# A change to a kernel

A Trainium2 kernel in raw Bass. Each change is traced through the code before it is run; then its result is given, and at the end why.

## The inputs

From the reference program:

~~~python
D_MODEL = 1024
BATCH = 1
SEQ = 1024
DEPTH = 1
PLE_DIM = 256
GRID_W = 64
H_DIFF = 4
DH_DIFF = 64
DV_DIFF = 2 * DH_DIFF
H_NA = 8
DH_NA = 64
WIN_R = 8
WIN_C = 16
N_BUCKETS = 32
MAX_DIST = 128
Q_BLOCK = 128
W_A = H_DIFF * DV_DIFF
W_B = H_NA * DH_NA
D_MIX = W_A + W_B
SPLITS = (
    2 * H_DIFF * DH_DIFF,
    2 * H_DIFF * DH_DIFF,
    W_A,
    W_A,
    W_B,
    W_B,
    W_B,
    W_B,
)
D_IN = sum(SPLITS)
EPS = 1e-6
NEG = -1e30
_first_inputs = first_inputs
_narrow_inputs = first_inputs
DEPTH_2 = 2
SSM_GROUP = 16
N_GROUPS = D_MODEL // SSM_GROUP
SSM_STATE = 64
DT_MIN = 1e-3
DT_MAX = 1e-1
N_HEADS = 8
QK_NOPE = 128
QK_ROPE = 64
V_HEAD = 128
Q_LORA = 384
KV_LORA = 256
ROPE_THETA = 10000.0
SM_SCALE = (QK_NOPE + QK_ROPE) ** -0.5
NEG_INF = -1e30
D_FF = 4 * D_MODEL
N_A_LAYERS = DEPTH_2 // 2
N_B_LAYERS = DEPTH_2 - N_A_LAYERS
DN_ALPHA = (2 * DEPTH_2) ** 0.25
DN_BETA = (8 * DEPTH_2) ** -0.25
LN_EPS = 1e-5
RMS_EPS = 1e-6
_drawn_inputs = setup_inputs
def setup_inputs(seed=0):
    out = dict(first_inputs(seed))
    for name, value in second_inputs(seed + 1).items():
        if name != "x":
            out[name + "_2"] = value
    return out
def setup_inputs(seed=0):
    import zlib
    import numpy as np
    out = dict(_drawn_inputs(seed))
    spreads = {}
    factors = {'ssm_lam_re_2': 8.0,
     'ssm_lam_im_2': 2.829,
     'ssm_log_dt_2': 2.872,
     'ssm_b_re_2': 3.937,
     'ssm_b_im_2': 3.941,
     'ssm_c_re_2': 4.003,
     'ssm_c_im_2': 3.935,
     'kv_norm_g_2': 8.0,
     'q_norm_g_2': 8.0}
    for name, (base, spread) in spreads.items():
        noise = np.random.default_rng([zlib.crc32(name.encode()), seed]).standard_normal(out[name].shape)
        drawn = base * np.exp(spread * noise) if base else spread * noise
        out[name] = __import__('jax').numpy.asarray(drawn.astype(out[name].dtype))
    for name, factor in factors.items():
        out[name] = (out[name] * factor).astype(out[name].dtype)
    return out
~~~

## The kernel

This version passes the check below. Parts that the changes do not touch are left out, as marked.

~~~python
from contextlib import ExitStack
import numpy as np
import concourse.bass as bass
from concourse import mybir
F32 = mybir.dt.float32
F32R = mybir.dt.float32r
I32 = mybir.dt.int32
ALU = mybir.AluOpType
ACT = mybir.ActivationFunctionType
AX_X = mybir.AxisListType.X
P = 128
SEQ = 1024
D = 1024
NT = SEQ // P
KT = D // P
HALF = 512
CH = 256
# ... lines 18 to 25 left out
PLE = 256
N_GROUPS, GCH, NST = 64, 16, 64
PAIRS = N_GROUPS // 2
# ... lines 29 to 48 left out
    def at(self, *idx):
        return Pair(self.hi[idx], self.lo[idx])
def f32(ap):
    return ap.bitcast(F32)
def mm3(nc, out, a, b, start, stop):
    nc.tensor.matmul(out, a.hi, b.hi, start=start, stop=False)
    nc.tensor.matmul(out, a.hi, b.lo, start=False, stop=False)
    return nc.tensor.matmul(out, a.lo, b.hi, start=False, stop=stop)
def stay_awake(nc, chip, bank, count, col=0):
# ... lines 58 to 62 left out
        self.ps = ctx.enter_context(nc.psum_tensor("banks", [P, 8, HALF], F32))
# ... lines 64 to 68 left out
    def at(self, name, kb, shape, dt=F32):
        self.count += 1
        return self.nc.alloc_sbuf_tensor_at(f"{name}_{self.count}", shape, dt, offset=int(BASE + kb * KB))
# ... lines 72 to 86 left out
class RowNorm:
    def __init__(self, nc, chip, tag, gain, shift, x, dst=None, banks=(4, 5, 6, 7)):
        self.nc, self.chip, self.x, self.dst, self.banks = nc, chip, x, dst, banks
# ... lines 90 to 101 left out
    def load(self, sp):
        for dst, src in zip((self.gtile, self.btile), self.params):
            sp.dma_start(dst[:, :], row_bcast(src)).then_inc(self.landed, 16)
    def centre(self, dve, j, src=None):
        v, x = self.nc.vector, self.x
        src = x[:, j, :] if src is None else src
# ... lines 108 to 111 left out
        for h in range(2):
            v.bn_stats(self.st[:, j % 2, h, :], src[:, h * HALF:(h + 1) * HALF]).then_inc(self.stat, 1)
# ... lines 114 to 143 left out
    def bank(self, j, q):
# ... lines 145 to 171 left out
class Stream:
    def __init__(self, nc, chip, ctx, tag, kb, kt, cols, sources, per=1):
# ... lines 174 to 177 left out
        self.bufs = [chip.pair(f"{tag}_buf{b}", at, [P, kt, cols]) if not isinstance(at, tuple) else
                     Pair(*(chip.at(f"{tag}_buf{b}_{part}", kb, [P, kt, cols], F32R) for part, kb in zip(("hi", "lo"), at)))
                     for b, at in enumerate(bufs)]
        self.held = chip.held
        self.landed, self.hi, self.split = sems(nc, ctx, tag, "landed hi split")
        self.begun = False
    def load(self, eng, n, first=False):
        if not first:
            eng.wait_ge(self.split, n)
        for dst, src in self.sources(self.raw, n):
            eng.dma_start(dst, src).then_inc(self.landed, 16)
# ... lines 189 to 193 left out
    def first_hi(self, act):
        act.wait_ge(self.landed, 16 * self.per)
        self.nc.scalar.activation(self.bufs[0].hi[:, :, :], self.raw[:, :, :], ACT.Copy).then_inc(self.hi, 1)
# ... lines 197 to 200 left out
    def do_split(self, pool, n, b, done=None):
# ... lines 202 to 209 left out
        for k in range(0, self.kt, per):
            hi, lo, raw = (t[:, k:k + per, :] for t in (buf.hi, buf.lo, self.raw))
            ins = nc.gpsimd.tensor_tensor(lo, raw, f32(hi), ALU.subtract)
        ins.then_inc(self.split, 1)
# ... lines 214 to 219 left out
class InPlaceStream:
# ... lines 221 to 223 left out
        self.bufs = [chip.pair(f"{tag}_buf{b}", kb, [P, kt, cols]) for b, kb in enumerate(kbs)]
        self.raws = [chip.at(f"{tag}_raw{b}", kb + size, [P, kt, cols]) for b, kb in enumerate(kbs)]
        self.landed, self.hi, self.split = sems(nc, None, tag, "landed hi split")
        self.begun = False
    def load(self, eng, n, first=False):
        if not first:
            eng.wait_ge(self.landed, 16 * self.per * n)
        for dst, src in self.sources(self.raws[n % 2], n):
            eng.dma_start(dst, src).then_inc(self.landed, 16)
    def first_hi(self, act):
        act.wait_ge(self.landed, 16 * self.per)
        self.nc.scalar.activation(self.bufs[0].hi[:, :, :], self.raws[0][:, :, :], ACT.Copy).then_inc(self.hi, 1)
# ... lines 236 to 245 left out
class Mixers:
    LOWS = (-14, 72, 88)
    def __init__(self, nc, chip, io):
        self.nc, self.chip, self.io = nc, chip, io
        at = chip.at
        self.xt = chip.pair("xt", 0, [P, KT, SEQ])
# ... lines 252 to 258 left out
        self.at = at("probsT", 120, [P, 2, SEQ])
# ... lines 260 to 272 left out
        small = at("mixsmall", 207.25, [P, 64])
        cols = iter(range(64))
        def take(shape):
            n = int(np.prod(shape))
            first = [next(cols) for _ in range(n)][0]
            t = small[:, first:first + n]
# ... lines 279 to 297 left out
UNITS = [(kind, n) for n in range(4) for kind in "DN"]
# ... lines 299 to 304 left out
def stage_mixers(nc, chip, io, ws, x1, x_rows):
# ... lines 306 to 334 left out
    def banked(cs, c):
        part = sorted(x % 3 for x in cs).index(c % 3)
        return chip.ps[:, 6, part * CH:(part + 1) * CH]
# ... lines 338 to 352 left out
    with ExitStack() as ctx:
# ... lines 354 to 358 left out
        (s_xs, s_xe, s_xp, s_xn, s_xt, s_xh, s_xl) = sems(nc, ctx, "mxn", "xs xe xp xn xt xh xl")
# ... lines 360 to 457 left out
        def _(pool):
            def split(piece):
                c, k = piece // 4, 2 * (piece % 4)
                w, src = m.w[c % 3], m.raw[c % 3][:, k:k + 2, :]
                pool.wait_ge(s_win[c % 3][piece % 4], 32 * (c // 3 + 1))
                if c:
                    nc.gpsimd.tensor_copy(w.hi[:, k:k + 2, :], src).then_inc(s_whi, 1)
                pool.wait_ge(s_whi, piece + 1)
                nc.gpsimd.tensor_tensor(w.lo[:, k:k + 2, :], src, f32(w.hi[:, k:k + 2, :]), ALU.subtract).then_inc(s_split, 1)
# ... lines 467 to 472 left out
            def head_roots(a):
# ... lines 474 to 476 left out
                nc.gpsimd.tensor_tensor(m.rq[:, a % 2, :], m.ss4[:, a % 2, :], chip.neghalf[:, 0:1].to_broadcast([P, 4]),
# ... lines 478 to 486 left out
            def gate(u, q):
# ... lines 488 to 490 left out
                if UNITS[u][0] == "D":
                    last.then_inc(s_gm, 1)
                    pool.wait_ge(s_gm, u + q + 1)
                    last = nc.gpsimd.tensor_tensor(zz, zz, m.gsub[:, :].unsqueeze(1).to_broadcast([P, 4, P]), ALU.mult)
                last.then_inc(s_gate, 1)
            def grid_bias(n, e):
# ... lines 497 to 501 left out
                nc.gpsimd.tensor_tensor(ev, ev, m.colmask[:, :].unsqueeze(1).to_broadcast([P, 14, GRID_W]),
# ... lines 503 to 569 left out
        def _(pe):
# ... lines 571 to 582 left out
            def project(r, ks=range(KT)):
# ... lines 584 to 591 left out
                else:
                    out, rows = chip.ps[:, 6, 0:CH], lambda cs, k: chunk_rows(cs[0], k)
                for k in ks:
                    last = mm3(nc, out, m.xt.at(slice(None), k, slice(j * P, j * P + P)), rows(cs, k), k == 0, k == KT - 1)
# ... lines 596 to 633 left out
            def transposes(g):
# ... lines 635 to 654 left out
                for bank, n, src in blocks:
                    last = nc.tensor.transpose(chip.ps[:, bank, n * P:(n + 1) * P], src, chip.ident[:, :])
# ... lines 657 to 677 left out
            def out_transposes(u, q):
# ... lines 679 to 686 left out
                for n in range(4):
                    src = m.yu[:, 4 * q + n, :] if UNITS[u][0] == "D" else m.vz[:, u % 2, 4 * q + n, P:2 * P]
                    last = nc.tensor.transpose(chip.ps[:, gate_bank(u), n * P:(n + 1) * P], src, chip.ident[:, :])
# ... lines 690 to 696 left out
            def begin_output(j):
# ... lines 698 to 701 left out
                for i, k in enumerate(column_block(u) for u in range(NU - 1)):
                    mm3(nc, chip.ps[:, j, 0:CH], m.yt.at(slice(None), k, slice(j * P, j * P + P)),
                        ws.bufs[0].at(slice(None), k, slice(None)), i == 0, False)
# ... lines 705 to 775 left out
        def _(act):
# ... lines 777 to 786 left out
            def norm_hi(j):
                for h in range(2):
                    act.wait_ge(s_xt, 2 * j + h + 1)
                    nc.scalar.activation(m.xt.hi[:, 4 * h:4 * h + 4, j * P:(j + 1) * P],
                                         chip.ps[:, 2 * (j % 2) + h, :].rearrange("p (k c) -> p k c", k=4),
                                         ACT.Copy).then_inc(s_xh, 1)
            def taken(r):
                cs, j = ROUNDS[r]
                act.wait_ge(s_p, r + 1)
                for c in sorted(cs):
                    src = banked(cs, c) if len(cs) == 2 else chip.ps[:, 6, 0:CH]
                    (values_taken if c % 2 else heads_taken)(c // 2, j, src)
            def values_taken(u, j, src):
# ... lines 800 to 808 left out
                nc.scalar.activation(m.vz[:, u % 2, j, :], src, ACT.Copy).then_inc(s_pe, 1)
            def heads_taken(u, j, src):
# ... lines 811 to 813 left out
                nc.scalar.activation(m.sq[:, a % 2, :, 0:DH], src.rearrange("p (h d) -> p h d", d=DH), ACT.Square,
# ... lines 815 to 819 left out
                nc.scalar.activation(head_rows(u, j), src, ACT.Copy).then_inc(s_pe, 1)
# ... lines 821 to 940 left out
        def _(dve):
# ... lines 942 to 945 left out
            def norm_lo(j):
                for h in range(2):
                    dve.wait_ge(s_xh, 2 * j + h + 1)
                    hi, lo = (t[:, 4 * h:4 * h + 4, j * P:(j + 1) * P] for t in (m.xt.hi, m.xt.lo))
# ... lines 950 to 959 left out
            def head_scale(a):
# ... lines 961 to 963 left out
                nc.vector.tensor_tensor(t, t, m.rq[:, a % 2, :].unsqueeze(2).to_broadcast([P, 4, DH]), ALU.mult).then_inc(s_qn, 1)
# ... lines 965 to 1147 left out
def product_stream(nc, chip, tag, w, raw, order, first, second, third):
    w_v = w.rearrange("(k p) n -> p k n", p=P)
    size = 4 * KT * CH // KB
    ws = Stream(nc, chip, None, tag + "w", (raw, first, second, third), KT, CH,
                lambda raw, n: [(raw[:, :, :], w_v[:, :, order[n] * CH:(order[n] + 1) * CH])])
    both, bufs = [], []
    for part in range(2):
        a, c = (at[part] if isinstance(at, tuple) else at + size * part for at in (first, third))
        low, last = min(a, c), abs(a - c) // size
        span = chip.at(f"{tag}w_span{part}", low, [P, last + 1, KT, CH], F32R)
        both.append(span[:, 0:last + 1:last, :, :].rearrange("p a k n -> p k a n"))
        bufs.append([span[:, (at - low) // size, :, :] for at in (a, c)])
    ws.bufs[0], ws.bufs[2] = (Pair(bufs[0][n], bufs[1][n]) for n in range(2))
# ... lines 1161 to 1168 left out
class Product:
    CHUNKS = D // CH
    WIDE = 2
    def __init__(self, nc, chip, tag, ws, rows, x, x_scale, norm, ready):
        self.nc, self.chip, self.ws, self.rows, self.x, self.x_scale, self.norm = nc, chip, ws, rows, x, x_scale, norm
# ... lines 1174 to 1184 left out
    def tile(self, out, n, b, j):
        for k in range(KT):
            last = mm3(self.nc, out, self.rows.at(slice(None), k, slice(j * P, j * P + P)),
                       self.ws.bufs[b].at(slice(None), k, slice(None)), k == 0, k == KT - 1)
        return last
    def step(self, j, k):
        return mm3(self.nc, self.chip.ps[:, j, 0:CH], self.rows.at(slice(None), k, slice(j * P, j * P + P)),
                   self.ws.bufs[0].at(slice(None), k, slice(None)), k == 0, k == KT - 1)
# ... lines 1193 to 1198 left out
    def pe(self, pe):
        ps, norm = self.chip.ps, self.norm
        for n in range(2):
            pe.wait_ge(self.ws.split, n + 1)
            for j in range(NT):
# ... lines 1204 to 1209 left out
                else:
                    self.tile(ps[:, j, 0:CH], n, n, j).then_inc(self.mm, 1)
        pe.wait_ge(self.ws.split, 4)
        for j in range(NT):
            pe.wait_ge(self.added, NT + j + 1 if j < 4 else self.narrow + j - 3)
            out = ps[:, j % 4, :].rearrange("p (a n) -> p a n", a=2)
            for k in range(KT):
                last = mm3(self.nc, out, self.rows.at(slice(None), k, slice(j * P, j * P + P)),
# ... lines 1218 to 1233 left out
    def dve(self, dve, between=None):
        def add(u, cols, bank):
            dve.wait_ge(self.mm, u + 1)
            xx = self.x[:, u % NT, cols]
            self.nc.vector.scalar_tensor_tensor(xx, xx, self.x_scale, bank, ALU.mult, ALU.add).then_inc(self.added, 1)
        for u in range(self.narrow):
            n, j = u // NT, u % NT
            add(u, slice(n * CH, (n + 1) * CH), self.chip.ps[:, j, 0:CH])
# ... lines 1242 to 1251 left out
def embedding_stream(nc, chip, io):
# ... lines 1253 to 1255 left out
    return InPlaceStream(nc, chip, "gew", (120, 140), KT + KP, CH,
                         lambda raw, n: [(raw[:, 0:KT, :], wg[:, :, n * CH:(n + 1) * CH]),
                                         (raw[:, KT:KT + KP, :], wp[:, :, n * CH:(n + 1) * CH])], per=2)
S5_PB = 4
class S5:
    def __init__(self, chip):
        self.chip = chip
        at = chip.at
        self.rot = [at(f"rot{c}", 160 + 16 * c, [P, PAIRS, NCHK]) for c in range(2)]
        self.ap = [at(f"a_powers{c}", 192 + 1.125 * c, [P, PAIRS, CL + 1]) for c in range(2)]
        self.apr = [at(f"a_powers_back{c}", 194.25 + c, [P, PAIRS, CL]) for c in range(2)]
        self.bb = [at(f"b_bar{c}", 196.25 + 2 * c, [P, PAIRS, GCH]) for c in range(2)]
        self.c = [at(f"c{c}", 200.25 + 2 * c, [P, PAIRS, GCH]) for c in range(2)]
# ... lines 1269 to 1274 stand in the diff
        self.lam_n = [at(f"lam_nat{c}", 136 + c / 2, [PAIRS, P]) for c in range(2)]
        self.ldt = at("log_dt", 137, [P, N_GROUPS])
        self.small = [at(f"brief{n}", 138 + 0.125 * n, [P, PAIRS]) for n in range(14)]
        self.early = [at(f"early{e}", -14 + 4 * e, [P, 2, S5_PB, CL, GCH]) for e in range(2)]
        self.first = at("p_first", -6, [P, S5_PB, CL, GCH])
        self.bsum = at("b_sum", -4, [P, PAIRS, GCH])
        self.ardif = at("a_difference_back", -2, [P, PAIRS, CL])
        self.csum = at("c_sum", 123.5, [P, PAIRS, GCH])
        self.pw = [at(f"pwtmp{n}", 125.5 + 2.25 * n, [P, S5_PB, CL + 1, GCH]) for n in range(3)]
        self.adif = at("a_difference", 132.25, [P, PAIRS, CL + 1])
        self.landed, self.made, kept0, kept1, self.summed, self.k = sems(chip.nc, None, "t5", "landed made kept0 kept1 summed k")
        self.kept = kept0, kept1
# ... lines 1287 to 1289 left out
        tt = self.chip.nc.gpsimd.tensor_tensor
# ... lines 1291 to 1297 left out
    def in_products(self, pool, i):
        tt, b, dst = self.chip.nc.gpsimd.tensor_tensor, self.ORDER[i], self.early[i % 2]
        rows, shape = slice(b * S5_PB, (b + 1) * S5_PB), [P, S5_PB, CL, GCH]
        if i >= 2:
            pool.wait_ge(self.kept[i % 2], 16 * (i // 2))
        pool.wait_ge(self.made, self.in_made(i - 1))
        for out, left, right in ((self.first[:, :, :, :], self.bsum, self.apr[0]), (dst[:, 1], self.bb[0], self.ardif),
                                 (dst[:, 0], self.bb[1], self.apr[1])):
            tt(out, left[:, rows, :].unsqueeze(2).to_broadcast(shape), right[:, rows, :].unsqueeze(3).to_broadcast(shape),
# ... lines 1307 to 1310 left out
    def keep(self, sp, i, io):
        sp.wait_ge(self.made, self.in_made(i))
        sp.dma_start(io["s_turns"][self.ORDER[i]], self.early[i % 2][:, :, :, :, :].rearrange(
            "p e a j c -> p (e a j c)")).then_inc(self.kept[i % 2], 16)
    def out_sums(self, pool):
        tt = self.chip.nc.gpsimd.tensor_tensor
# ... lines 1317 to 1320 left out
    def out_products(self, pool, b):
        rows, shape = slice(b * S5_PB, (b + 1) * S5_PB), [P, S5_PB, CL + 1, GCH]
        pool.wait_ge(self.summed, 3)
        for out, left, right in zip(self.pw, (self.csum, self.c[0], self.c[1]), (self.ap[0], self.adif, self.ap[1])):
            self.chip.nc.gpsimd.tensor_tensor(
                out[:, :, :, :], left[:, rows, :].unsqueeze(2).to_broadcast(shape),
                right[:, rows, :].unsqueeze(3).to_broadcast(shape), ALU.mult).then_inc(self.k, 1)
    def load(self, sp, io):
        for c, name in enumerate(("ssm_lam_re_2", "ssm_lam_im_2")):
            sp.dma_start(self.lam_n[c][:, :], io[name].rearrange("(a q) s -> a (q s)", q=2)).then_inc(self.landed, 16)
        sp.dma_start(self.ldt[:, :], row_bcast(io["ssm_log_dt_2"])).then_inc(self.landed, 16)
        for c, name in enumerate(("ssm_b_re_2", "ssm_b_im_2")):
            sp.dma_start(self.braw[c][:, :, :], io[name].rearrange("(a q) s c -> (q s) a c", q=2)).then_inc(self.landed, 16)
        for c, name in enumerate(("ssm_c_re_2", "ssm_c_im_2")):
            for h in range(2):
                sp.dma_start(self.cdup[c][:, :, h * NST:(h + 1) * NST],
# ... lines 1337 to 1342 stand in the diff
    narrow = 2 * NT
    p_rows = io["p"].rearrange("(q j) d -> q j d", j=NT)
    with ExitStack() as ctx:
        s_mm, s_ev, s_tr, s_v, s_e, s_ap, s_bb, s_cc, s_p, s_pn, s_ph, s_pl, s_t, s_hi, s_lo = sems(
            nc, ctx, "wo", "mm ev tr v e ap bb cc p pn ph pl t hi lo")
        (lr, li, dt, x1, th, q, r, s2, mag, ar, ai, cr, ci, den) = t.small
        am = t.ur
        co, s1, t0, t1 = t.co, t.s1, t.t0, t.t1
        pn = chip.at("p", 140, [P, NT // 2, PLE])
        block = ctx.enter_context(nc.Block())
        def two_tiles(z, i):
            return z[:, :, 2 * i * P:(2 * i + 2) * P].rearrange("p k (t c) -> p t k c", t=2)
        def p_bank(i):
            return chip.ps[:, (5, 6, 7, 5)[i], :].rearrange("p (t k c) -> p t k c", t=2, k=KP)
        def bank(j, h):
            return chip.ps[:, 4 + 2 * (j % 2) + h, :]
        def columns(z, j, h):
            return z[:, 4 * h:4 * h + 4, j * P:(j + 1) * P]
        @block.sync
        def _(sp):
# ... lines 1363 to 1371 left out
            then.load(sp, 0, first=True)
# ... lines 1373 to 1375 left out
        def _(pool):
# ... lines 1377 to 1383 left out
            then.do_split(pool, 0)
# ... lines 1385 to 1389 left out
        def _(pe):
            def output_rows(c, n, bank):
                for b in range(4):
                    last = nc.tensor.transpose(chip.ps[:, bank, b * P:(b + 1) * P], t.cdup[c][:, 4 * n + b, :],
                                               chip.ident[:, :])
                last.then_inc(s_tr, 1)
            def embeddings(i):
                for j in range(2):
                    for k in range(KP):
                        last = nc.tensor.transpose(p_bank(i)[:, j, k, :], pn[:, (2 * i + j) % 4, k * P:(k + 1) * P],
                                                   chip.ident[:, :])
                last.then_inc(s_pn, 1)
            def tile(out, n, b, j, blocks=range(KT)):
                for k in blocks:
# ... lines 1404 to 1409 stand in the diff
                pe.wait_ge(s_ev, narrow + j + 1)
                for h in range(2):
                    for k in range(4):
                        last = nc.tensor.transpose(bank(j, h)[:, k * P:(k + 1) * P],
                                                   x[:, j, (4 * h + k) * P:(4 * h + k + 1) * P], chip.ident[:, :])
                    last.then_inc(s_t, 1)
            for u in range(narrow):
                n, j = u // NT, u % NT
# ... lines 1418 to 1422 left out
                tile(chip.ps[:, u % 4, 0:CH], n, n, j, blocks).then_inc(s_mm, 1)
                if u == 9:
                    pe.wait_ge(t.landed, 160)
                    for c in range(2):
                        nc.tensor.transpose(chip.ps[:, 4, c * PAIRS:(c + 1) * PAIRS], t.lam_n[c][:, :],
                                            chip.ident[0:PAIRS, 0:PAIRS]).then_inc(s_tr, 1)
# ... lines 1429 to 1447 left out
            for j in range(NT):
                pe.wait_ge(s_ev, narrow + j - 3)
                out = chip.ps[:, j % 4, :].rearrange("p (a n) -> p a n", a=2)
                for k in range(KT):
                    last = mm3(nc, out, yt.at(slice(None), k, slice(j * P, j * P + P)), ws.both.at(slice(None), k),
                               k == 0, k == KT - 1)
                last.then_inc(s_mm, 1)
                if j == 1:
                    pe.wait_ge(s_pl, 4)
                    pe.wait_ge(s_cc, 8)
# ... lines 1458 to 1463 stand in the diff
                act.wait_ge(s_tr, 3 + 2 * c + n)
                src = chip.ps[:, (5, 6, 7, 4)[2 * c + n], :].rearrange("p (a q c) -> p a q c", q=2, c=GCH)
                for h in range(2):
                    rows = slice(NST * h, NST * h + NST)
                    nc.scalar.activation(t.c[c][rows, n * 16:(n + 1) * 16, :], src[rows, :, h, :], ACT.Copy).then_inc(s_cc, 1)
            def embeddings(i):
                act.wait_ge(s_pn, i + 1)
                nc.scalar.activation(two_tiles(pt.hi, i), p_bank(i), ACT.Copy).then_inc(s_ph, 1)
# ... lines 1472 to 1478 left out
            nc.scalar.activation(t.mag8[:, :], x1[:, :], ACT.Exp, scale=float(CL)).then_inc(s_e, 1)
            act.wait_ge(s_v, 13)
            nc.scalar.activation(s1[:, :], r[:, :], ACT.Sin).then_inc(s_e, 1)
# ... lines 1482 to 1487 left out
            for j in range(NT):
                for h in range(2):
                    act.wait_ge(s_t, 2 * j + h + 1)
                    nc.scalar.activation(columns(xt.hi, j, h), bank(j, h).rearrange("p (k c) -> p k c", k=4),
                                         ACT.Copy).then_inc(s_hi, 1)
        @block.vector
        def _(dve):
            tiles, lows, embedded, ticks = [0], [0], [0], [0]
            def add():
# ... lines 1497 to 1499 left out
                if u < narrow:
                    xx, by = x[:, u % NT, (u // NT) * CH:(u // NT + 1) * CH], chip.ps[:, u % 4, 0:CH]
# ... lines 1502 to 1504 left out
            def low_parts():
                j = lows[0]
                lows[0] += 1
                for h in range(2):
                    dve.wait_ge(s_hi, 2 * j + h + 1)
                    nc.vector.tensor_tensor(columns(xt.lo, j, h), bank(j, h).rearrange("p (k c) -> p k c", k=4),
                                            f32(columns(xt.hi, j, h)), ALU.subtract).then_inc(s_lo, 1)
            def embedding_low():
# ... lines 1513 to 1515 left out
                nc.vector.tensor_tensor(two_tiles(pt.lo, i), p_bank(i), f32(two_tiles(pt.hi, i)),
# ... lines 1517 to 1524 left out
            def link(ins):
                ticks[0] += 1
                ins.then_inc(s_v, 1)
                if ticks[0] % 4 == 0:
                    turn()
                dve.wait_ge(s_v, ticks[0])
            def tt(out, a, b, op):
                link(nc.vector.tensor_tensor(out, a, b, op))
# ... lines 1533 to 1543 left out
            for h in range(2):
                rows = slice(NST * h, NST * h + NST)
                link(nc.vector.tensor_copy(dt[rows, :], t.ldt[rows, :].rearrange("p (a q) -> p a q", q=2)[:, :, h]))
            link(nc.vector.tensor_copy(lr[:, :], chip.ps[:, 4, 0:PAIRS]))
            link(nc.vector.tensor_copy(li[:, :], chip.ps[:, 4, PAIRS:2 * PAIRS]))
            tt(x1[:, :], lr[:, :], dt[:, :], ALU.mult)
            tt(th[:, :], li[:, :], dt[:, :], ALU.mult)
            link(nc.vector.tensor_scalar(q[:, :], th[:, :], INV_2PI, ROUND_MAGIC, ALU.mult, ALU.add))
            link(nc.vector.tensor_scalar(q[:, :], q[:, :], -ROUND_MAGIC, None, ALU.add))
            link(nc.vector.scalar_tensor_tensor(r[:, :], q[:, :], -PI_A, th[:, :], ALU.mult, ALU.add))
            link(nc.vector.scalar_tensor_tensor(r[:, :], q[:, :], -PI_B, r[:, :], ALU.mult, ALU.add))
            link(nc.vector.scalar_tensor_tensor(r[:, :], q[:, :], -PI_C, r[:, :], ALU.mult, ALU.add))
            link(nc.vector.tensor_scalar(r[:, :], r[:, :], PI_SAFE, None, ALU.min))
            link(nc.vector.tensor_scalar(r[:, :], r[:, :], -PI_SAFE, None, ALU.max))
            dve.wait_ge(s_e, 5)
            tt(t0[:, :], s2[:, :], s2[:, :], ALU.mult)
            link(nc.vector.tensor_scalar(co[:, :], t0[:, :], -2.0, 1.0, ALU.mult, ALU.add))
            tt(ar[:, :], mag[:, :], co[:, :], ALU.mult)
            tt(ai[:, :], mag[:, :], s1[:, :], ALU.mult)
            link(nc.vector.tensor_scalar(am[:, :], ar[:, :], -1.0, None, ALU.add))
            tt(t0[:, :], lr[:, :], lr[:, :], ALU.mult)
            tt(t1[:, :], li[:, :], li[:, :], ALU.mult)
            tt(den[:, :], t0[:, :], t1[:, :], ALU.add)
            link(nc.vector.reciprocal(den[:, :], den[:, :]))
            tt(t0[:, :], am[:, :], lr[:, :], ALU.mult)
            tt(t1[:, :], ai[:, :], li[:, :], ALU.mult)
            tt(cr[:, :], t0[:, :], t1[:, :], ALU.add)
            tt(cr[:, :], cr[:, :], den[:, :], ALU.mult)
            tt(t0[:, :], ai[:, :], lr[:, :], ALU.mult)
            tt(t1[:, :], am[:, :], li[:, :], ALU.mult)
            tt(ci[:, :], t0[:, :], t1[:, :], ALU.subtract)
            tt(ci[:, :], ci[:, :], den[:, :], ALU.mult)
            link(nc.vector.memset(t.ap[0][:, :, 0:1], 1.0))
            link(nc.vector.memset(t.ap[1][:, :, 0:1], 0.0))
            link(nc.vector.tensor_copy(t.ap[0][:, :, 1:2], ar[:, :].unsqueeze(2)))
            link(nc.vector.tensor_copy(t.ap[1][:, :, 1:2], ai[:, :].unsqueeze(2)))
            for w in (1, 2, 4):
                by = [z[:, :, w:w + 1].to_broadcast([P, PAIRS, w]) for z in t.ap]
                cmul([z[:, :, w + 1:2 * w + 1] for z in t.ap], [z[:, :, 1:w + 1] for z in t.ap], by,
                     t.bt[0][:, :, 0:w], t.bt[1][:, :, 0:w])
            dve.sem_inc(s_ap, 1)
            coef = [z[:, :].unsqueeze(2).to_broadcast([P, PAIRS, GCH]) for z in (cr, ci)]
            cmul([z[:, :, :] for z in t.bb], coef, [z[:, :, :] for z in t.braw], t.bt[0][:, :, :], t.bt[1][:, :, :])
            dve.sem_inc(s_bb, 1)
            while lows[0] < NT:
# ... lines 1589 to 1607 stand in the diff
        square()
    link(nc.vector.memset(t.rot[0][:, :, 0:1], 1.0))
    link(nc.vector.memset(t.rot[1][:, :, 0:1], 0.0))
    for k in range(7):
        n = 1 << k
        pairs = min(PAIRS, 512 // n)
        for a in range(0, PAIRS, pairs):
            some = slice(a, a + pairs)
# ... lines 1616 to 1625 stand in the diff
            square()
def stage_gated_embedding(nc, chip, io, ws, xt, pt, x, t):
    KP = PLE // P
    chunks = D // CH
    with ExitStack() as ctx:
        s_mm, s_sig, s_pr, s_ev, s_rot = sems(nc, ctx, "ge", "mm sig pr ev rot")
        sig = chip.at("gate", 96, [P, 2, CH])
        tmp = [chip.at(f"rot_tmp{n}", 98 + 2 * n, [P, 512]) for n in range(2)]
# ... lines 1634 to 1650 left out
            t.out_products(pool, 0)
        @block.tensor
        def _(pe):
            for n in range(chunks):
                pe.wait_ge(ws.split, n + 1)
                for j in range(NT):
                    u = n * NT + j
                    if u >= 4:
# ... lines 1659 to 1664 stand in the diff
            pe.wait_ge(s_ev, chunks * NT - 3)
            stay_awake(nc, chip, 0, 9)
        @block.scalar
        def _(act):
            for u in range(chunks * NT):
                act.wait_ge(s_mm, u + 1)
                if u >= 2:
                    act.wait_ge(s_pr, u - 1)
                nc.scalar.activation(sig[:, u % 2, :], chip.ps[:, 2 * (u % 4), 0:CH], ACT.Sigmoid).then_inc(s_sig, 1)
        @block.vector
        def _(dve):
            tiles, calls = [0], [0]
            def gated():
# ... lines 1678 to 1680 left out
                nc.vector.tensor_tensor(sig[:, u % 2, :], sig[:, u % 2, :], chip.ps[:, 2 * (u % 4) + 1, 0:CH],
                                        ALU.mult).then_inc(s_ev, 1)
                dve.wait_ge(s_ev, u + 1)
                xx = x[:, u % NT, (u // NT) * CH:(u // NT + 1) * CH]
# ... lines 1685 to 1689 left out
            rotations(nc, dve, t, tmp, s_rot, between)
            while tiles[0] < chunks * NT:
                gated()
def stage_s5(nc, chip, io, t, x, y, then):
    NB, PB, GB = 8, S5_PB, 8
    n1 = CL + 1
    with ExitStack() as ctx:
        (s_z, s_q, p0_in, p1_in, s_dec, s_pt, s_ptc, s_kt, s_ke, s_tm, s_xb, s_ut, s_uc, s_s, s_h, s_hw, s_y, s_g, s_bb, s_sc,
         s_sr) = sems(nc, ctx, "s5", "z q p0 p1 dec pt ptc kt ke tm xb ut uc s h hw y g bb sc sr")
# ... lines 1699 to 1706 left out
        pt = [chip.at(f"pt{c}", 134.5 + 2 * c, [P, PB, P]) for c in range(2)]
# ... lines 1708 to 1713 left out
        def pairs(z, b):
            return z[:, b * PB:(b + 1) * PB, :]
        @block.sync
        def _(sp):
# ... lines 1718 to 1721 left out
            for kept in t.kept:
                sp.wait_ge(kept, 48)
# ... lines 1724 to 1726 left out
            for b in range(NB):
# ... lines 1728 to 1735 left out
                if b == NB - 2:
                    sp.wait_ge(s_h, 2 * (NB // 2))
                    then.load_ahead(sp)
        @block.gpsimd
        def _(pool):
# ... lines 1741 to 1767 left out
            then.split_ahead(pool, (s_h, 2 * NB))
        @block.tensor
        def _(pe):
# ... lines 1771 to 1778 left out
            def in_matrix(b):
# ... lines 1780 to 1785 left out
                src = t.early[b] if b < 2 else p[b % 2]
                for c in range(2):
                    for a in range(PB):
                        last = nc.tensor.transpose(chip.ps[:, (4 if b else 0) + c, a * P:(a + 1) * P],
                                                   src[:, c, a, :, :].rearrange("p j c -> p (j c)"), chip.ident[:, :])
                last.then_inc(s_pt, 1)
            def chunk_states(b):
# ... lines 1793 to 1796 left out
                for c in range(2):
                    for gg in range(GB):
                        a, h = gg // 2, gg % 2
                        last = nc.tensor.matmul(chip.ps[NST * h:NST * h + NST, 6 + c, a * P:(a + 1) * P],
                                                pt[c][:, a, NST * h:NST * h + NST], u[b % 3][:, gg, :],
# ... lines 1802 to 1863 left out
        def _(act):
# ... lines 1865 to 1877 left out
            def in_matrix_out(b):
# ... lines 1879 to 1881 left out
                for c in range(2):
                    nc.scalar.activation(pt[c][:, :, :].rearrange("p a n -> p (a n)"), chip.ps[:, (4 if b else 0) + c, :],
                                         ACT.Copy).then_inc(s_ptc, 1)
            def in_columns(b):
                if b >= 2:
                    act.wait_ge(s_kt, b - 1)
                for c in range(2):
                    nc.scalar.activation(bbs[b % 2][c][:, :, :], pairs(t.bb[c], b), ACT.Copy,
                                         scale=(1.0, -1.0)[c]).then_inc(s_bb, 1)
            def decays(b):
                if b >= 2:
                    act.wait_ge(s_sc, 2 * b - 2)
                nc.scalar.activation(decay[b % 2][:, :, 1:NCHK], t.mag8[:, b * PB:(b + 1) * PB].unsqueeze(2).to_broadcast(
# ... lines 1895 to 1934 left out
        def _(dve):
            S = [chip.ps[:, 6 + c, :].rearrange("p (a n) -> p a n", a=PB) for c in range(2)]
            tt = nc.vector.tensor_tensor
            def by_rotation(b, m, at, kept, turns):
                r0, r1 = (pairs(z, b)[:, :, 0:m] for z in t.rot)
                (w0, w1), (x0, x1) = ([z[:, :, 0:m] for z in kept], [z[:, :, 0:m] for z in S])
# ... lines 1941 to 1969 left out
            nc.vector.tensor_tensor(diag[:, :, :], chip.ident[0:GCH, 0:GCH].unsqueeze(1).to_broadcast([GCH, N_GROUPS, GCH]),
                                    t.d[:, :].unsqueeze(2).to_broadcast([GCH, N_GROUPS, GCH]), ALU.mult).then_inc(s_z, 1)
# ... lines 1972 to 1981 left out
class GatedStream(Stream):
# ... lines 1983 to 1988 left out
    def load_ahead(self, sp):
        for dst, src in self.sources(self.ahead, 0):
            sp.dma_start(dst, src).then_inc(self.landed, 16)
    def split_ahead(self, pool, done):
        buf = self.bufs[0]
# ... lines 1994 to 1999 left out
def stage_glu(nc, block, chip, ws, y, yt, gt, then):
    with ExitStack() as ctx:
# ... lines 2002 to 2012 left out
        def _(sp):
# ... lines 2014 to 2017 left out
            then.load(sp, 0, first=True)
        @block.gpsimd
        def _(pool):
            ws.split_all(pool, KT, s_mm, 2)
            then.do_split(pool, 0, 0, (s_mm, 2 * KT - 2))
        @block.tensor
        def _(pe):
            def turn(n):
                k, h, bank = quad(n)
                if n >= 4:
                    pe.wait_ge(s_tlo, n - 3)
                for j in range(4):
                    last = nc.tensor.transpose(chip.ps[:, bank, j * P:(j + 1) * P],
                                               y[:, 4 * h + j, k * P:(k + 1) * P], chip.ident[:, :])
                last.then_inc(s_t, 1)
            def step(b, u, h, part, k):
                return mm3(nc, chip.ps[:, 2 * u + part, :], ws.bufs[b].at(slice(None), k, slice(part * P, part * P + P)),
# ... lines 2035 to 2119 left out
class HiddenWeights:
    def __init__(self, nc, chip, tag, kbs, w):
        self.nc, self.w, self.held = nc, w.rearrange("(k p) n -> p k n", p=P), chip.held
        size = 4 * KT * FB // KB
        self.bufs = [chip.pair(f"{tag}_buf{b}", kb, [P, KT, FB]) for b, kb in enumerate(kbs)]
        self.raws = [chip.at(f"{tag}_raw{b}", kb + size, [P, KT, FB]) for b, kb in enumerate(kbs)]
        self.landed, self.hi, self.split = sems(nc, None, tag, "landed hi split")
# ... lines 2127 to 2130 left out
    def do_split(self, pool, n, b):
        buf, raw = self.bufs[b], self.raws[b]
# ... lines 2133 to 2136 left out
        for k in range(0, KT, 2):
            ins = self.nc.gpsimd.tensor_tensor(buf.lo[:, k:k + 2, :], raw[:, k:k + 2, :], f32(buf.hi[:, k:k + 2, :]),
                                               ALU.subtract)
        ins.then_inc(self.split, 1)
class TermWeights:
# ... lines 2142 to 2144 left out
    def __init__(self, nc, chip, tag, raw, at, w):
# ... lines 2146 to 2150 left out
        self.bufs = [chip.pair(f"{tag}_buf{b}", at + 16 * b, [P, FB // P, D]) for b in range(2)]
        self.landed, self.hi, self.split = sems(nc, None, tag, "landed hi split")
# ... lines 2153 to 2184 left out
    def do_split(self, pool, n, b):
        buf = self.bufs[b]
# ... lines 2187 to 2189 left out
        for c in range(4):
            cols = slice(c * CH, (c + 1) * CH)
            ins = self.nc.gpsimd.tensor_tensor(buf.lo[:, :, cols], self.raw[:, :, cols], f32(buf.hi[:, :, cols]), ALU.subtract)
        ins.then_inc(self.split, 1)
def stage_mlp(nc, block, chip, tag, product, w1, w2, xt, x, at1, at2, norm, store=None, latent=None, heads=None):
# ... lines 2195 to 2199 left out
    with ExitStack() as ctx:
# ... lines 2201 to 2321 left out
        def _(pe):
# ... lines 2323 to 2326 left out
            def hidden_unit(n, b, u):
                h, m = u // M, u % M
                pe.wait_ge(s_sq, n * U1 + (u + 1))
                for k in range(KT):
                    last = mm3(nc, chip.ps[:, u, :], ws1.bufs[b].at(slice(None), k, slice(m * P, m * P + P)),
                               xt.at(slice(None), k, slice(h * HALF, h * HALF + HALF)), k == 0, k == KT - 1)
# ... lines 2333 to 2338 left out
            def output_unit(n, b, w, bank, begun=False):
                t, c = w // 2, w % 2
                for m in range(M):
                    last = mm3(nc, chip.ps[:, bank, :], slot(t // 4, 2 * m + t % 4 // 2).at(slice(None), slice(t % 2 * P, t % 2 * P + P)),
                               ws2.bufs[b].at(slice(None), m, slice(c * HALF, c * HALF + HALF)),
                               m == 0 and not begun, m == M - 1)
                last.then_inc(s_m2, 1)
            def rows_so_far(t, bank):
                for c in range(2):
                    nc.tensor.matmul(chip.ps[:, bank + c, :], chip.ident[:, :], x[:, t, c * HALF:(c + 1) * HALF],
# ... lines 2349 to 2528 left out
        def _(dve):
# ... lines 2530 to 2547 left out
            def sums(n, h):
                a11, a21, a12, a22 = r[:, 0, 0:PAIR], r[:, 0, PAIR:HALF], r[:, 1, 0:PAIR], r[:, 1, PAIR:HALF]
                s1, s2, s3, s4 = raw1[:, h, 1, :], raw2[:, h, 0, :], raw3[:, h, 0, :], raw3[:, h, 1, :]
# ... lines 2551 to 2553 left out
                tt(s1, a21, a22, ALU.add).then_inc(s_alo, 1)
                tt(s3, a11, a21, ALU.subtract).then_inc(s_alo, 1)
                dve.wait_ge(s_alo, n * 18 + (9 * h + 10))
                tt(s2, s1, a11, ALU.subtract).then_inc(s_alo, 1)
# ... lines 2558 to 2562 left out
                for i, (lo, raw, hi) in enumerate(((a.lo[:, h, 1, :], s1, a.hi[:, h, 1, :]),
# ... lines 2564 to 2578 left out
            def add(t, c, bank, at):
                dve.wait_ge(s_m2, at + (S2 + 1))
                xx = x[:, t, c * HALF:(c + 1) * HALF]
                nc.vector.tensor_tensor(xx, xx, chip.ps[:, bank, :], ALU.add).then_inc(s_acc, 1)
            def add_half(h, at, then):
                for j in range(4):
                    for c in range(2):
                        add(4 * h + j, c, 4 + (2 * j + c) % 4, at + (2 * j + c))
                    if j in then:
                        dve.wait_ge(s_acc, at + 2 * j + 6)
                        norm.centre(dve, then[j])
# ... lines 2590 to 2662 left out
class Latents:
    WIDTH = (KV_LORA, Q_LORA)
    BANK = (6, 7, 6, 7, 4, 5, 6, 7)
    def __init__(self, nc, chip, io, rows):
        at = chip.at
        self.nc, self.chip, self.io, self.rows = nc, chip, io, rows
# ... lines 2669 to 2687 left out
        self.landed = sems(nc, None, "latld", "kv q small")
# ... lines 2689 to 2716 left out
    def angles(self, dve):
        v, ticks = self.nc.vector, [0]
        def link(ins):
            ticks[0] += 1
            ins.then_inc(self.angled, 1)
            dve.wait_ge(self.angled, ticks[0])
# ... lines 2723 to 2789 left out
    def turn(self, pe, j):
# ... lines 2791 to 2794 left out
        bank = self.chip.ps[:, self.BANK[j], :]
# ... lines 2796 to 2801 left out
    def high(self, act, j):
        act.wait_ge(self.turned, j + 1)
        bank = self.chip.ps[:, self.BANK[j], :]
# ... lines 2805 to 2809 left out
    def low(self, dve, j):
        bank, v = self.chip.ps[:, self.BANK[j], :], self.nc.vector
# ... lines 2812 to 2817 left out
        v.tensor_tensor(lo, bank[:, 3 * P:4 * P], f32(hi), ALU.subtract).then_inc(self.lows, 1)
# ... lines 2819 to 2875 left out
        self.landed, self.hi, self.split = sems(nc, None, "hw", "landed hi split")
# ... lines 2877 to 2880 left out
        for n, at in enumerate((NOPE + 32, NOPE)):
# ... lines 2882 to 2896 left out
        self.landed, self.hi, self.split = sems(nc, None, "vw", "landed hi split")
# ... lines 2898 to 2907 left out
    def at(self, k):
        return Pair(*(t[:, k, :, :].rearrange("p a n -> p (a n)") for t in (self.w.hi, self.w.lo)))
def stage_attention(nc, block, chip, io, latent, heads, ot, product):
    KQ, KV = Q_LORA // P, KV_LORA // P
    cqt, kropet, wp = latent.cqt, latent.kropet, heads.w
    with ExitStack() as ctx:
# ... lines 2914 to 2924 left out
        pt = chip.at("pt", 52, [P, 2, SEQ])
# ... lines 2926 to 3078 left out
        def _(act):
# ... lines 3080 to 3100 left out
            for h in range(N_HEADS):
# ... lines 3102 to 3107 left out
                for t in range(NT):
                    w = min(t + 1, 4) * P
                    act.wait_ge(s_t, h * NT + t + 1)
                    nc.scalar.activation(pt[:, t % 2, 0:w], chip.ps[:, 4, 0:w], ACT.Copy).then_inc(s_ta, 1)
# ... lines 3112 to 3119 left out
        def _(dve):
# ... lines 3121 to 3156 left out
            for h in range(N_HEADS):
# ... lines 3158 to 3172 left out
                for t in range(NT):
# ... lines 3174 to 3177 left out
                    if t >= 4:
                        dve.wait_ge(s_t, h * NT + t + 1)
                        nc.vector.tensor_copy(pt[:, t % 2, HALF:(t + 1) * P], chip.ps[:, 5, 0:(t - 3) * P]).then_inc(s_td, 1)
# ... lines 3181 to 3192 left out
def build(nc, io):
    with ExitStack() as ctx:
        chip = Chip(nc, ctx)
# ... lines 3196 to 3199 left out
        xt = chip.pair("x1t", 0, [P, KT, SEQ])
        pt = chip.pair("pt", 104, [P, PLE // P, SEQ])
# ... lines 3202 to 3218 left out
        after = chip.pair("h2t", 0, [P, KT, SEQ])
# ... lines 3220 to 3280 left out
~~~

## The check

Each version is built for the chip and then run in the instruction-level simulator with its race detector on. The run must end, and the outputs must be finite and agree with the reference within bounds. A version can fail by a data race, a semaphore race, a deadlock, NaN or inf, wrong values, a read of memory that it has not written, or a refusal by the build. The simulator fills memory that was never written with NaN and refuses most reads of bytes that still belong to an earlier tile.

## Change 1, to the kernel above

~~~diff
--- before.py
+++ after.py
@@ -1269,6 +1269,7 @@
         self.d = at("d", 204.25, [GCH, N_GROUPS])
         kept = [at(f"small{n}", 204.5 + 0.125 * n, [P, PAIRS]) for n in range(8)]
         self.mag8, self.co, self.s1, self.t0, self.t1, self.t2, self.ur, self.ui = kept
+        self.tt, self.uu = (at(f"small_pair{n}", 204.5 + 0.125 * n, [P, 2, PAIRS]) for n in (3, 6))
         self.braw = [at(f"b_raw{c}", 120 + 2 * c, [P, PAIRS, GCH]) for c in range(2)]
         self.cdup = [at(f"c_nat{c}", 124 + 4 * c, [P, 8, P]) for c in range(2)]
         self.bt = [at(f"b_tmp{n}", 132 + 2 * n, [P, PAIRS, GCH]) for n in range(2)]
@@ -1337,6 +1338,7 @@
                              io[name].rearrange("(b g) c s -> (g c) b s", b=8)).then_inc(self.landed, 16)
         sp.dma_start(self.d[:, :], io["ssm_d_2"].rearrange("(g c) -> c g", c=GCH),
                      allow_slow_non_contiguous=True).then_inc(self.landed, 16)
+GATE_BEGUN = [[(0, 0, k) for k in range(KT - 1)], [(2, 0, k) for k in range(4)]]
 def stage_mixer_product(nc, chip, io, ws, yt, x, xt, pt, t, then):
     chunks = D // CH
     KP = PLE // P
@@ -1404,6 +1406,11 @@
                     last = mm3(nc, out, yt.at(slice(None), k, slice(j * P, j * P + P)),
                                ws.bufs[b].at(slice(None), k, slice(None)), k == 0, k == blocks[-1])
                 return last
+            def begin_gate(u):
+                for bank, k0, k in GATE_BEGUN[u]:
+                    src = pt if bank % 2 else xt
+                    mm3(nc, chip.ps[:, bank, 0:CH], src.at(slice(None), k, slice(u * P, u * P + P)),
+                        then.bufs[0].at(slice(None), k0 + k, slice(None)), k == 0, False)
             def turn(j):
                 if j >= 2:
                     pe.wait_ge(s_lo, 2 * j - 2)
@@ -1458,6 +1465,9 @@
                 if j:
                     turn(j - 1)
             turn(NT - 1)
+            pe.wait_ge(then.split, 1)
+            for u in range(2):
+                begin_gate(u)
         @block.scalar
         def _(act):
             def output_rows(c, n):
@@ -1589,19 +1599,18 @@
                 turn()
 def rotations(nc, dve, t, tmp, s_rot, between):
     ticks = [0]
-    def link(ins):
+    def link(ins, wait=True):
         ticks[0] += 1
         ins.then_inc(s_rot, 1)
         between()
-        dve.wait_ge(s_rot, ticks[0])
-    def tt(out, a, b, op):
-        link(nc.vector.tensor_tensor(out, a, b, op))
+        if wait:
+            dve.wait_ge(s_rot, ticks[0])
+    def tt(out, a, b, op, wait=True):
+        link(nc.vector.tensor_tensor(out, a, b, op), wait)
     def square():
-        tt(t.t0[:, :], t.ur[:, :], t.ur[:, :], ALU.mult)
-        tt(t.t1[:, :], t.ui[:, :], t.ui[:, :], ALU.mult)
-        tt(t.t2[:, :], t.ur[:, :], t.ui[:, :], ALU.mult)
+        tt(t.tt[:, :, :], t.uu[:, :, :], t.uu[:, :, :], ALU.mult)
+        link(nc.vector.scalar_tensor_tensor(t.ui[:, :], t.ui[:, :], 2.0, t.ur[:, :], ALU.mult, ALU.mult))
         tt(t.ur[:, :], t.t0[:, :], t.t1[:, :], ALU.subtract)
-        tt(t.ui[:, :], t.t2[:, :], t.t2[:, :], ALU.add)
     link(nc.vector.tensor_copy(t.ur[:, :], t.co[:, :]))
     link(nc.vector.tensor_scalar(t.ui[:, :], t.s1[:, :], -1.0, None, ALU.mult))
     for _ in range(3):
@@ -1616,10 +1625,10 @@
             br, bi = (z[:, some].unsqueeze(2).to_broadcast([P, pairs, n]) for z in (t.ur, t.ui))
             (r0, r1), (a0, a1) = ([z[:, some, n:2 * n] for z in t.rot], [z[:, some, 0:n] for z in t.rot])
             uu, ww = (z[:, 0:pairs * n].rearrange("p (a n) -> p a n", n=n) for z in tmp)
-            tt(uu, a0, br, ALU.mult)
+            tt(uu, a0, br, ALU.mult, wait=False)
             tt(ww, a1, bi, ALU.mult)
             tt(r0, uu, ww, ALU.subtract)
-            tt(uu, a0, bi, ALU.mult)
+            tt(uu, a0, bi, ALU.mult, wait=False)
             tt(ww, a1, br, ALU.mult)
             tt(r1, uu, ww, ALU.add)
         if k < 6:
@@ -1659,6 +1668,8 @@
                         pe.wait_ge(s_ev, u - 3)
                     for src, k0, kn, bank in ((xt, 0, KT, 2 * (u % 4)), (pt, KT, KP, 2 * (u % 4) + 1)):
                         for k in range(kn):
+                            if u < 2 and (bank, k0, k) in GATE_BEGUN[u]:
+                                continue
                             last = mm3(nc, chip.ps[:, bank, 0:CH], src.at(slice(None), k, slice(j * P, j * P + P)),
                                        ws.bufs[n % 2].at(slice(None), k0 + k, slice(None)), k == 0, k == kn - 1)
                     last.then_inc(s_mm, 1)
~~~

### Trace

1. The diff, hunk by hunk.
- Hunk 1: new names `t.tt` at 204.875 KiB and `t.uu` at 205.25 KiB, each [P, 2, PAIRS] fp32.
- Hunk 2: `GATE_BEGUN` lists k = 0..6 of bank 0 for u = 0 and k = 0..3 of bank 2 for u = 1.
- Hunk 3: `begin_gate(u)` issues `mm3` into `chip.ps[:, bank, 0:CH]` from `xt` and `then.bufs[0]`, start at k == 0, no stop, no increment.
- Hunk 4: PE, after `turn(NT - 1)`, waits `then.split >= 1` and runs `begin_gate(0)`, `begin_gate(1)`.
- Hunk 5: `link` gains `wait`; `square` becomes three instructions on `t.tt`, `t.uu`, `t.ui`, `t.ur`.
- Hunk 6: two products into `uu` skip the `s_rot` wait.
- Hunk 7: the gated stage skips the matmuls already begun.

2. Bytes of the new names. Each `small{n}` is 32 × 4 = 128 bytes, 0.125 KiB. n = 3, 4 are `t0`, `t1`, so `tt[:, 0]` is `t0` and `tt[:, 1]` is `t1`. n = 6, 7 are `ur`, `ui`, so `uu` covers both. `uu` ends at 205.5 KiB, where `small7` already ended; no space is added. Both are SBUF fp32 from partition 0, legal for VectorE.

3. Who writes `uu` under that name? Nobody: `tensor_copy(t.ur...)` and `tensor_scalar(t.ui...)` write those bytes as `small6`, `small7`, each followed by the `s_rot` wait, and `square` then reads them as `uu`. Likewise `tt` is written and read back as `t0`, `t1`. These are fixed-address tensors from `alloc_sbuf_tensor_at`, not pool tiles, and the bytes are written before each read. The kernel's own streams are built on the same overlay: `InPlaceStream.raws` at `kb + size` is loaded by DMA beside `chip.pair(..., kb)`, and `product_stream` spans overlay buffers. Physically the reads see written data; whether the simulator's earlier-tile check follows names here is not shown by the printed lines, so this stays a residual risk.

4. Arithmetic of `square`. Instruction 1 gives t0 = ur², t1 = ui². Instruction 2 gives ui = (ui × 2) × ur with `ur` still old, since `ur` is written only by instruction 3, ur = t0 − t1 from the old squares. The old code gave ui = t2 + t2 = 2·ur·ui; doubling is exact, so the values match. All three keep the wait, so the overwrite of `ui` follows the completed read of `uu`.

5. The skipped waits. Take ticks N (`uu = a0·br`, no wait) and N+1 (`ww = a1·bi`, wait `s_rot >= N+1`). `s_rot` counts only these links, so N+1 is reached only when both have completed; `r0 = uu − ww` then reads finished data. Is the pair independent? Tick N writes `tmp[0]`, tick N+1 writes `tmp[1]` and reads `rot[1]`, `ui`: disjoint. The earlier reader of `uu` (the `r0` or `r1` line) still waits on itself before `uu` is rewritten. `between()` still runs at every link and touches `sig`, `x` and PSUM. Fewer links mean fewer `between` calls, and `while tiles[0] < chunks * NT: gated()` finishes the remaining tiles. If a left-out line waits on a fixed `s_rot` count, the shorter `square` would matter; `s_rot` is created in this stage and the lines are left out.

6. Accumulation across the stages. u = 0, n = 0, j = 0: bank 0 gets k = 0..6 early, start at k = 0; the gated stage skips (0, 0, 0..6) and issues k = 7 with start False, stop True. Bank 1 tuples are (1, 8, k), not listed, so they run in full. u = 1: bank 2 gets k = 0..3 early, then k = 4..7; bank 3 in full. `then.bufs[0]` is `ws.bufs[0]` of chunk n = 0, columns `u * P` equal `j * P`. The Trainium skill, PSUM — Partial Sum Buffer, states that a start clears bits only in its own bank and that other engines' accesses leave them alone. No printed matmul starts in bank 0 or 2 between the halves: `stay_awake(nc, chip, 0, 9)` comes after the loop. `last` is still defined by the bank 1 or 3 matmuls.

7. Are banks 0 and 2 free at `begin_gate`? The wide tiles use bank j % 4: j = 4 in bank 0, j = 6 in bank 2, read by VectorE's `add`, counted on `s_ev` (narrow = 16). `turn(7)` waits `s_ev >= 16 + 7 + 1 = 24`, which covers all adds, including tile 4 (count 21) and tile 6 (count 23). The turns use banks 4 to 7. That wait closes the PSUM question.

8. Are the weights ready? `pe.wait_ge(then.split, 1)` follows `then.do_split(pool, 0)` in this same stage's pool program, so the increment arrives without the gated stage. The later `pe.wait_ge(ws.split, 1)` is simply met again. The pool's own waits before the split are left out; the split was already issued in this block, and PE's new wait stands after all its increments, so no cycle through PE can form.

9. Is `xt` ready? `begin_gate(0)` reads `xt.hi`, `xt.lo` at columns 0:128, k = 0..6; `begin_gate(1)` columns 128:256, k = 0..3. These are written by ScalarE (`s_hi`) and `low_parts` (`s_lo`, counts 1..2 for j = 0, 3..4 for j = 1). `turn(j)` waits `s_lo >= 2j − 2`: `turn(7)` waits 12, covering tiles 0..5. Each low write itself waited `s_hi >= 2j + h + 1`, so the high parts are ordered as well. Writes still in flight are tiles 6 and 7, columns 768:1024, disjoint in bytes from those read. `pt` is not read early since both banks are even.

10. Matmuls without an increment at the block's end. The begun matmuls carry no semaphore. Their readers are ScalarE's sigmoid, after `s_mm >= u + 1`, raised by a later matmul. The Trainium skill, TensorE: Matmul & The Clock Gate, states that matmuls start and finish in program order, so that increment covers the early ones. `then.bufs[0]` is next overwritten for n = 2, behind waits in left-out lines that this diff does not alter; those overwrites already had to follow chunk 0's matmuls, which complete after the early ones. `begin_output` has the same open-group form, in the version that passes the check.

11. Weighing. No printed line gives a certain fault. The PSUM reuse is closed by `pe.wait_ge(s_ev, narrow + j + 1)` at j = 7, the `xt` reads by `pe.wait_ge(s_lo, 2 * j - 2)`, the unwaited products by the next link's `dve.wait_ge(s_rot, ticks[0])`. The riskiest new access is the read of `t.uu` over bytes written as `ur` and `ui`, closed in order by the `s_rot` wait of the preceding link; a name-based refusal there would be the first failure, and a race report on the unwaited links the second. The forecast is that the version passes.

Verdict before the run: it passes the check (chance of passing: 80 in 100).

### Result

The version read memory that it had not written, or went out of bounds.

~~~text
RuntimeError: Attempt to read data for sbuf tensor small_pair6_79_9003 (id: 84) accessed memory that's potentially conflicting with
  - small6_76_9000 (line 71, 
~~~

## Trying a fix

The message refuses a read through `small_pair6_79_9003` (id: 84), the 79th `at` name and so `t.uu`; `small6_76_9000` is the 76th, `t.ur`. It is cut after `line 71,`. `uu` starts at 204.5 + 6 × 0.125 = 205.25 KiB, exactly where `small6` starts. The two `link` lines before `square` write those bytes as `t.ur` and `t.ui`; the first instruction of `square` reads them as `t.uu`. The `s_rot` waits order this, but the bytes belong to the other tensors. The added `self.tt, self.uu` line set it off; step 3 left this as a residual risk. `t.tt`, written and then read as `t.t0` and `t.t1`, has the same slip. One allocation must own all eight, with single and paired names as its slices; mending the allocation keeps the shorter `square`.

~~~diff
--- before.py
+++ after.py
@@ -1268,7 +1268,7 @@
         self.c = [at(f"c{c}", 200.25 + 2 * c, [P, PAIRS, GCH]) for c in range(2)]
         self.d = at("d", 204.25, [GCH, N_GROUPS])
-        kept = [at(f"small{n}", 204.5 + 0.125 * n, [P, PAIRS]) for n in range(8)]
-        self.mag8, self.co, self.s1, self.t0, self.t1, self.t2, self.ur, self.ui = kept
-        self.tt, self.uu = (at(f"small_pair{n}", 204.5 + 0.125 * n, [P, 2, PAIRS]) for n in (3, 6))
+        kept = at("small", 204.5, [P, 8, PAIRS])
+        self.mag8, self.co, self.s1, self.t0, self.t1, self.t2, self.ur, self.ui = (kept[:, n, :] for n in range(8))
+        self.tt, self.uu = kept[:, 3:5, :], kept[:, 6:8, :]
         self.braw = [at(f"b_raw{c}", 120 + 2 * c, [P, PAIRS, GCH]) for c in range(2)]
         self.cdup = [at(f"c_nat{c}", 124 + 4 * c, [P, 8, P]) for c in range(2)]
~~~

Every write and read of the eight small values now goes through one tensor, so neither `uu` nor `tt` meets a foreign owner. The span stays 8 × 0.125 = 1 KiB, 204.5 to 205.5. The names become views that are sliced again, as `product_stream` does with `span`; a left-out use that needs a whole tensor is the small risk. The unwaited products and the early `begin_gate` matmuls may not have been fully tested before the stop, though their counts hold. Chance of passing: 88 in 100.

The patched version passed the check.

The run confirms that slices of one tensor end the refusal; the patched version was not run on a chip. The patch only quiets the check: addresses, instructions and waits stay as they were. It gives up no overlap and no part of the change. "One allocation must own all eight" is too strong: `tt` and `uu` cover four of them, `t0`, `t1`, `ur` and `ui`, and one owner per pair would do. No run tested the `tt` half alone.

## Why change 1 failed

The rule comes from the check's description and the message: bytes belong to the tensor that wrote them, and most reads under another tensor's name are refused, fixed addresses included. Before the change `square` read the squares and the rotation values under the names that had written them. Only the checker objects: the code shows that the bytes hold the intended values and that each write is followed by `dve.wait_ge(s_rot, ticks[0])` before the read.

The trace in hindsight. Step 3 found the fault and let it go. It asked who writes `uu` under that name and answered "Nobody", then said "whether the simulator's earlier-tile check follows names here is not shown by the printed lines". The check states that most reads of bytes still belonging to an earlier tile are refused; the step set fixed-address tensors apart as "not pool tiles". Its sentence that the kernel's own streams "are built on the same overlay" was false: in `InPlaceStream`, `raws` is written by DMA as `raws[n % 2]` and read as `raws[0]`, the same name, and in `product_stream` both `both` and `bufs` are slices of one `span`. The second is the pattern that the patched version follows.

Step 11 named a name-based refusal as the first possible failure, yet rested on the access being closed in order "by the `s_rot` wait", which settles order, not ownership, and forecast a pass. Its "No printed line gives a certain fault" was false: the added allocation line, the two `link` lines that write `t.ur` and `t.ui`, and the read of `t.uu` in `square` are all printed. The addresses in step 2 and the counts in steps 7 and 9 recount correctly. The patched version kept the early matmuls and the unwaited products, and passed.

To carry over. When a change allocates a new tensor over bytes already held by named tensors, check that the last write to the bytes of each read was made under the same tensor name; a semaphore wait orders the access but does not transfer ownership in the simulator. A wider view does not meet this refusal when it and the narrow names are slices of one tensor; its reads and writes still need their order.
